# A change to a kernel

A Trainium2 kernel in Tile. Each change is traced through the code before it is run; then its result is given, and at the end why.

## The inputs

From the reference program:

~~~python
D_MODEL = 1024
BATCH = 1
SEQ = 512
DEPTH = 1
DEC_BATCH = 1
DEC_SEQ = 2048
PAST_LEN = 128
POOL_WINDOWS = (2, 4, 8, 16)
POOL_GROUPS = len(POOL_WINDOWS)
POOL_WIDTH = D_MODEL // 2
POOL_GROUP_DIM = POOL_WIDTH // POOL_GROUPS
N_HEADS = 8
QK_NOPE_DIM = 64
QK_ROPE_DIM = 32
QK_HEAD_DIM = QK_NOPE_DIM + QK_ROPE_DIM
V_HEAD_DIM = 64
Q_LORA_RANK = 256
KV_LORA_RANK = 128
ATTN_WIDTH = N_HEADS * V_HEAD_DIM
MIX_WIDTH = POOL_WIDTH + ATTN_WIDTH
IN_PROJ_WIDTH = POOL_WIDTH + Q_LORA_RANK + KV_LORA_RANK + QK_ROPE_DIM
Q_BLOCK = 128
ROPE_THETA = 10000.0
D_FF = 2816
CONV_WIDTH = 3
EPS = 1e-6
kernel_name = 'hymba_pool_mla_convffn_encoder'
_drawn_inputs = setup_inputs
def setup_inputs(seed: int = 0) -> dict:
    key = jax.random.key(seed)
    ks = jax.random.split(key, 20)
    f32 = jnp.float32
    def normal(k, shape, scale):
        return jax.random.normal(k, shape, f32) * scale
    def gain(k, shape):
        return 1.0 + 0.02 * jax.random.normal(k, shape, f32)
    return {
        'x_prompt': normal(ks[0], (BATCH, SEQ, D_MODEL), 1.0),
        'x_sample': normal(ks[1], (DEC_BATCH, DEC_SEQ, D_MODEL), 1.0),
        'norm_mix_g': gain(ks[2], (DEPTH, D_MODEL)),
        'w_in': normal(ks[3], (DEPTH, D_MODEL, IN_PROJ_WIDTH), D_MODEL ** -0.5),
        'q_norm_g': gain(ks[4], (DEPTH, Q_LORA_RANK)),
        'w_uq': normal(ks[5], (DEPTH, Q_LORA_RANK, N_HEADS * QK_HEAD_DIM), Q_LORA_RANK ** -0.5),
        'kv_norm_g': gain(ks[6], (DEPTH, KV_LORA_RANK)),
        'w_ukv': normal(ks[7], (DEPTH, KV_LORA_RANK, N_HEADS * (QK_NOPE_DIM + V_HEAD_DIM)), KV_LORA_RANK ** -0.5),
        'w_pool': normal(ks[8], (DEPTH, POOL_GROUPS, POOL_GROUP_DIM, POOL_GROUP_DIM), POOL_GROUP_DIM ** -0.5),
        'pool_scale': gain(ks[9], (DEPTH, POOL_WIDTH)),
        'w_out': normal(ks[10], (DEPTH, MIX_WIDTH, D_MODEL), MIX_WIDTH ** -0.5),
        'norm_ffn_g': gain(ks[11], (DEPTH, D_MODEL)),
        'w_up': normal(ks[12], (DEPTH, D_MODEL, 2 * D_FF), D_MODEL ** -0.5),
        'conv_w': normal(ks[13], (DEPTH, CONV_WIDTH, 2 * D_FF), CONV_WIDTH ** -0.5),
        'conv_b': normal(ks[14], (DEPTH, 2 * D_FF), 0.02),
        'w_down': normal(ks[15], (DEPTH, D_FF, D_MODEL), D_FF ** -0.5),
        'final_norm_g': gain(ks[16], (D_MODEL,)),
    }
def setup_inputs(seed=0):
    import zlib
    import numpy as np
    out = dict(_drawn_inputs(seed))
    spreads = {}
    factors = {'norm_mix_g': 4.712,
     'q_norm_g': 8.0,
     'kv_norm_g': 8.0,
     'pool_scale': 4.962,
     'norm_ffn_g': 13.149,
     'conv_b': 13.503,
     'final_norm_g': 8.164}
    for name, (base, spread) in spreads.items():
        noise = np.random.default_rng([zlib.crc32(name.encode()), seed]).standard_normal(out[name].shape)
        drawn = base * np.exp(spread * noise) if base else spread * noise
        out[name] = jnp.asarray(drawn.astype(out[name].dtype))
    for name, factor in factors.items():
        out[name] = (out[name] * factor).astype(out[name].dtype)
    return out
~~~

## The kernel

This version passes the check below. Parts that the changes do not touch are left out, as marked.

~~~python
import math
from contextlib import ExitStack
import numpy as np
import concourse.bass as bass
import concourse.tile as tile
from concourse import bass_isa, mybir
from concourse.masks import make_identity
from concourse._compat import with_exitstack
F16 = mybir.dt.float16
F32 = mybir.dt.float32
F32R = mybir.dt.float32r
I32 = mybir.dt.int32
AF = mybir.ActivationFunctionType
ALU = mybir.AluOpType
AX = mybir.AxisListType
PSUM = bass.MemoryType.PSUM
DRAM = bass.MemoryType.DRAM
P = 128
D = 1024
KT = D // P
POOL_W = 512
QL = 256
KVL = 128
RD = 32
HR = RD // 2
ND = 64
QKD = ND + RD
H = 8
ZW = POOL_W + QL + KVL + RD
LATW = ZW - POOL_W
EPS = 1e-6
WINDOWS = (2, 4, 8, 16)
HALO = 8
CT = 256
NT = CT // P
LN_SHIFT = math.log(2.0 ** 14)
SCORE_SCALE = 1.0 / math.sqrt(QKD)
VW = 130
def pow2(e):
    return float(2.0 ** e)
@with_exitstack
def encoder(ctx, tc, ins, outs, seq_names=("x_prompt", "x_sample")):
# ... lines 43 to 48 left out
        seqs.append(dict(x=ins[name][0], y=out[0], S=s, base=base, name=name))
        base += s
    NTOK = base
    DFF = ins["w_down"].shape[1]
    NF = DFF // P
    cpool = ctx.enter_context(tc.tile_pool(name="const", bufs=1))
    dram = ctx.enter_context(tc.tile_pool(name="dram", bufs=1, space=DRAM))
    def tp(name, bufs, side="left", **kw):
        return tc.tile_pool(name=name, bufs=bufs, side=side, reuse_waits="tile", **kw)
    def small(shape, name, dt=F32, p=cpool, **kw):
        return p.tile(shape, dt, name=name, **kw)
    ident = small([P, P], "ident")
# ... lines 61 to 67 left out
    def pow2_scale(m, k, p=cpool, bufs=None):
# ... lines 69 to 75 left out
        c = p.tile([P, n], F32, name=f"p2c{i}", tag=tags[0], bufs=bufs)
        s = p.tile([P, n], F32, name=f"p2s{i}", tag=tags[1], bufs=bufs)
        inv = p.tile([P, n], F32, name=f"p2i{i}", tag=tags[2], bufs=bufs)
# ... lines 79 to 84 left out
    def mul(name, a, b, k=1.0, p=cpool):
        o = p.tile(list(a.shape), F32, name=name)
        if b.shape[-1] == 1:
            dve.tensor_scalar(out=o, in0=a, scalar1=b[:, 0:1], scalar2=k, op0=ALU.mult, op1=ALU.mult)
        else:
            dve.scalar_tensor_tensor(out=o, in0=a, scalar=k, in1=b, op0=ALU.mult, op1=ALU.mult)
        return o
    def recip(name, a, k=1.0, p=cpool):
        o = p.tile(list(a.shape), F32, name=name)
        if k != 1.0:
            dve.tensor_scalar(out=o, in0=a, scalar1=1.0 / k, scalar2=None, op0=ALU.mult)
            dve.reciprocal(o, o)
        else:
            dve.reciprocal(o, a)
        return o
    def split(hi, lo, src, scale=1.0):
        splits((hi, lo, src, scale))
    def splits(*parts):
        for hi, _, src, scale in parts:
            if isinstance(scale, float):
                act.activation(hi, src, AF.Copy, scale=scale)
            else:
                act.activation(hi, src, AF.Identity, scale=scale)
        for hi, lo, src, scale in parts:
            if isinstance(scale, float) and scale == 1.0:
                dve.tensor_tensor(out=lo, in0=src, in1=hi, op=ALU.subtract)
            else:
                dve.scalar_tensor_tensor(out=lo, in0=src, scalar=scale, in1=hi, op0=ALU.mult, op1=ALU.subtract)
    def scale_in_place(src, scale):
        dve.tensor_scalar(out=src, in0=src, scalar1=scale, scalar2=None, op0=ALU.mult)
    def split_by_pool(hi, lo, src, scale):
        if scale is not None:
            scale_in_place(src, scale)
        act.activation(hi, src, AF.Copy)
        pool.tensor_tensor(out=lo, in0=src, in1=hi, op=ALU.subtract)
    def rsqrt_steps(p, t, name):
        n = t.shape[-1]
        r = p.tile([P, n], F32, name=f"r_{name}", tag=f"rs_r{n}")
        pool.tensor_tensor(out=r, in0=t, in1=neg_half[:, :n], op=ALU.pow)
        yield r
        a = p.tile([P, n], F32, name=f"ra_{name}", tag=f"rs_a{n}")
        dve.tensor_tensor(out=a, in0=r, in1=r, op=ALU.mult)
        dve.scalar_tensor_tensor(out=a, in0=a, scalar=-0.5, in1=t, op0=ALU.mult, op1=ALU.mult)
        dve.scalar_tensor_tensor(out=r, in0=a, scalar=1.5, in1=r, op0=ALU.add, op1=ALU.mult)
        yield r
    def rsqrt_newton(p, t, name, mid=None):
        steps = rsqrt_steps(p, t, name)
        next(steps)
        if mid:
            mid()
        return next(steps)
    for s in seqs:
        S = s["S"]
        n = s["name"]
        s["qn"] = dram.tile([P, 2, 4, S], F16, name=f"qn_{n}")
        s["qr"] = dram.tile([P, 2, 2, S], F16, name=f"qr_{n}")
        s["kn"] = dram.tile([P, 2, 4, S], F16, name=f"kn_{n}")
        s["kr"] = dram.tile([RD, 2, S], F16, name=f"kr_{n}")
        s["mp"] = dram.tile([P, 2, 4, S], F16, name=f"mp_{n}")
        s["ma"] = dram.tile([S, 512], F32, name=f"ma_{n}")
        s["x1"] = dram.tile([S, D], F32, name=f"x1_{n}")
        s["h2"] = dram.tile([S, 2 * D], F16, name=f"h2_{n}")
    THREE = ((0, 0), (0, 1), (1, 0))
# ... lines 148 to 150 left out
    V = vpool.tile([P, NTOK // P, H, VW], F16, name="V")
# ... lines 152 to 154 left out
    def load_head(s, h):
        S = s["S"]
        i = 0 if s is seqs[0] else 1
        kt = kq[i].tile([QKD, 2, S], F16, name=f"K_{s['base']}_{h}", tag="K")
        qt = kq[i].tile([QKD, 2, S], F16, name=f"Q_{s['base']}_{h}", tag="Q")
# ... lines 160 to 174 left out
    NC = len(chunks)
    with tp("wA", 1) as wA, tp("pA", 2) as pA, tc.manual_schedule():
        rope_row = wA.tile([P, max(s["S"] for s in seqs) // P, 2 * 16], F32, name="rope_row")
        w_in_s = wA.tile([P, KT, 2, ZW], F16, name="w_in_s")
        w_uq_s = wA.tile([P, 2, 2, 768], F16, name="w_uq_s")
        w_k_s = wA.tile([P, 2, 512], F16, name="w_k_s")
        w_v_s = wA.tile([P, 2, 512], F16, name="w_v_s")
        w_pl_s = wA.tile([P, 4, 2, P], F16, name="w_pl_s")
        gs = small([P, 19], "gs")
        edge = wA.tile([P, 4, 2 * HALO], F32, name="edge")
        def load_x(k):
# ... lines 186 to 189 left out
            ch["xt"] = pA.tile([P, NT, D], F32, name=f"x_{ch['id']}", tag="xt")
# ... lines 191 to 195 left out
            ch["rc"] = pA.tile([P, 2, CT], F32, name=f"rc_{ch['id']}", tag="rc", bufs=3)
            if k > 0:
                nc.sync.dma_start(ch["rc"], ins["rope_col"][:, :, a0:a0 + CT])
        def norm_sq(p, src, name, xn, steps=None):
            ssq = p.tile([P, NT], F32, name=f"ssq_{name}", tag="ssq")
            for t in range(NT):
                if steps:
                    next(steps)
                if xn is src:
                    junk = p.tile([P, D], F32, name=f"junk_{name}{t}", tag="junk", bufs=1)
                else:
                    junk = xn[:, t, :]
                act.activation(junk, src[:, t, :], AF.Square, accum_out=ssq[:, t:t + 1])
            return ssq
        def norm_ap(*a):
            for _ in norm_steps(*a):
                pass
# ... lines 213 to 225 left out
        def norm_rows(p, src, name, xn):
            norm_ap(p, src, name, xn, norm_sq(p, src, name, xn))
        def norm_T(ps, xn, hT, name, kp, g0):
            tpt = ps.tile([P, 2, CT], F32, name=f"tp_{name}{kp}", tag="mm" if ps is psM else "tp")
            for j in range(2):
                k = 2 * kp + j
                for t in range(NT):
                    pe.transpose(tpt[:, j, t * P:(t + 1) * P], xn[:, t, k * P:(k + 1) * P], ident)
            splits(*((hT[:, k, 0, :], hT[:, k, 1, :], tpt[:, k % 2, :], gs[:, g0 + k:g0 + k + 1])
                     for k in (2 * kp, 2 * kp + 1)))
# ... lines 236 to 243 left out
        w_lat_r = rawL.tile([P, KT, LATW], F32, name="w_lat_r")
        w_up_r = rawU.tile([P, KT, POOL_W], F32, name="w_up_r")
        w_uq_r = raw.tile([P, 2, H * QKD], F32, name="w_uq_r")
        w_ukv_r = raw.tile([P, H, 2, 64], F32, name="w_ukv_r")
        w_pl_r = raw.tile([P, 4, P], F32, name="w_pl_r")
        grow = raw.tile([23, P], F32, name="grow")
        crow = raw.tile([2 * NF, 4, P], F32, name="crow")
        am = raw.tile([P, 16], F32, name="am")
        amp = raw.tile([P, 8], F32, name="amp")
# ... lines 253 to 274 left out
        load_x(2)
        def amax(col, src, axis=AX.X, dst=None):
            d = am if dst is None else dst
            dve.tensor_reduce(d[:, col:col + 1], src, axis=axis, op=ALU.max, apply_absolute_value=True)
        def all_max(a, b):
            pool.partition_all_reduce(amr[:, a:b], am[:, a:b], channels=P, reduce_op=bass_isa.ReduceOp.max)
        gps = psL.tile([P, LATW], F32, name="gps", tag="lat")
        pe.transpose(gps[:, :23], grow, ident[:23, :23])
        def s1a(k):
            if k < NC:
                norm_rows(pA, chunks[k]["xt"], chunks[k]["id"], chunks[k]["xt"])
# ... lines 286 to 289 left out
        def w_lat_max(k):
            amax(k, w_lat_r[:, 2 * k:2 * k + 2, :], AX.XY, dst=amp)
# ... lines 292 to 306 left out
        def s1b(k, kp):
            if k >= NC:
                return
            ch = chunks[k]
            if kp == 0:
                ch["hT"] = pA.tile([P, KT, 2, CT], F16, name=f"hT_{ch['id']}", tag="hT")
            norm_T(psM if k <= 1 else psA, ch["xt"], ch["hT"], ch["id"], kp, 0)
        sw, _ = pow2_scale(amr[:, 4:5], 15)
        def split_lat(k):
            split(w_in_s[:, k, 0, POOL_W:ZW], w_in_s[:, k, 1, POOL_W:ZW], w_lat_r[:, k, :], sw[:, 0:1])
        def splits_lat():
            for kp in range(4):
                s1b(0, kp)
                split_lat(2 * kp)
                split_lat(2 * kp + 1)
                if kp in (2, 3):
                    yield
# ... lines 324 to 334 left out
        def lat(k, ts, hook=None):
            ch = chunks[k]
            hT = ch["hT"]
            if ts[0] == 0:
                ch["ssq2"] = pA.tile([P, NT * 2], F32, name=f"ssq2_{ch['id']}", tag="ssq2")
                ch["kr"] = pA.tile([P, NT, RD], F32, name=f"kr_{ch['id']}", tag="kr")
                ch["lps"] = []
            for t in ts:
                if k == 1:
                    lp = psM.tile([P, 512], F32, name=f"lp_{ch['id']}{t}", tag="mm")[:, 0:LATW]
                else:
                    lp = psL.tile([P, LATW], F32, name=f"lp_{ch['id']}{t}", tag="lat")
# ... lines 347 to 354 left out
            for t in ts:
                lp = ch["lps"][t]
                for j, (c0, c1) in enumerate(((0, QL), (QL, QL + KVL))):
                    junk = pA.tile([P, D], F32, name=f"junkl_{ch['id']}{t}{j}", tag="junk", bufs=1)
# ... lines 359 to 362 left out
        def lat_norm(k):
# ... lines 364 to 369 left out
            latn = pA.tile([P, NT, QL + KVL], F32, name=f"latn_{id_}", tag="latn")
# ... lines 371 to 376 left out
            krr = pA.tile([P, NT, RD], F32, name=f"krr_{id_}", tag="krr")
            kt_ = pA.tile([P, NT, RD], F32, name=f"kt_{id_}", tag="krt")
# ... lines 379 to 387 left out
        def split_up(a, b):
            for k in range(a, b):
                hi, lo = (w_in_s[:, k, i, 0:POOL_W] for i in range(2))
                if k % 2:
                    split_by_pool(hi, lo, w_up_r[:, k, :], None)
                else:
                    split(hi, lo, w_up_r[:, k, :], swu[:, 0:1])
# ... lines 395 to 407 left out
        cps = psA.tile([P, 512], F32, name="cps", tag="tp")[:, 0:8 * NF].rearrange("p (k f) -> p k f", k=4)
# ... lines 409 to 427 left out
        def upool(k, m):
            ch = chunks[k]
            if m == 0:
                ch["u"] = pA2.tile([P, 4, CT + 2 * HALO], F32, name=f"u_{ch['id']}", tag="u")
            u = ch["u"]
            mp, j = divmod(m, 2)
            if j == 0:
                ch["ups"] = psM.tile([P, 2, CT], F32, name=f"ups_{ch['id']}{mp}", tag="mm")
# ... lines 436 to 444 left out
        def lat_T(k, part):
            ch = chunks[k]
            id_, latn, s, a0 = ch["id"], ch["latn"], ch["s"], ch["a0"]
            if part == 0:
                ch["lT"] = pA2.tile([P, 3, 2, CT], F16, name=f"lT_{id_}", tag="lT", bufs=2)
            lT = ch["lT"]
            t_ = psA.tile([P, 2, CT], F32, name=f"tl_{id_}{part}", tag="tp")
# ... lines 452 to 457 left out
            krT = pA2.tile([RD, 2, CT], F16, name=f"krT_{id_}", tag="krT", bufs=1)
# ... lines 459 to 464 left out
        def keys_values(k, part):
            ch = chunks[k]
            id_, lT, s, a0 = ch["id"], ch["lT"], ch["s"], ch["a0"]
            if part == 0:
                ks = pA2.tile([P, 2, 4, CT], F16, name=f"ks_{id_}", tag="ks", bufs=1)
                for mp in range(2):
                    kps = psM.tile([P, 2, CT], F32, name=f"kps_{id_}{mp}", tag="mm")
# ... lines 472 to 479 left out
            for t in range(NT):
                vps = psM.tile([P, 512], F32, name=f"vps_{id_}{t}", tag="mm")
# ... lines 482 to 485 left out
        def queries(k):
            ch = chunks[k]
            id_, lT, s, a0 = ch["id"], ch["lT"], ch["s"], ch["a0"]
            qs = pA2.tile([P, 2, 4, CT], F16, name=f"qs_{id_}", tag="qs", bufs=1)
            qrs = pA2.tile([P, 2, 2, CT], F16, name=f"qrs_{id_}", tag="qrs", bufs=1)
            def qmm(c0, nm):
                qps = psM.tile([P, 2, CT], F32, name=f"qps_{nm}", tag="mm")
                for j in range(2):
                    n = 0
                    for kk in range(2):
                        for a, b in THREE:
                            pe.matmul(qps[:, j, :], w_uq_s[:, kk, a, c0 + j * P:c0 + (j + 1) * P], lT[:, kk, b, :],
                                      start=n == 0, stop=n == 5)
                            n += 1
                return qps
            qa = pA2.tile([P, 2, CT], F32, name=f"qa_{id_}", tag="qa", bufs=1)
            qb = pA2.tile([P, 2, CT], F32, name=f"qb_{id_}", tag="qb", bufs=1)
# ... lines 503 to 514 left out
        def pool_sums(k, u, eng):
            ch = chunks[k]
            c, last, id_ = ch["c"], ch["last"], ch["id"]
            W = CT + 2 * HALO
            bufs_ = [pA2.tile([P, 4, W], F32, name=f"s{id_}_{j}", tag=f"s{j}", bufs=1) for j in range(2)]
# ... lines 520 to 534 left out
            for cond, a, e in ((c == 0, 0, 0), (last, CT - HALO, HALO)):
                if cond:
                    for j in range(2):
                        tmp = pA2.tile([P, 2, HALO], F32, name=f"e{id_}_{j}_{e}", tag="edget", bufs=4)
# ... lines 539 to 549 left out
            pls = pA2.tile([P, 2, 4, CT], F16, name=f"pls_{id_}", tag="pls", bufs=1)
# ... lines 551 to 554 left out
        def pool_mix(k):
            ch = chunks[k]
            id_, s, a0, pls = ch["id"], ch["s"], ch["a0"], ch["pls"]
            ms = pA2.tile([P, 2, 4, CT], F16, name=f"ms_{id_}", tag="ms", bufs=1)
            for gp in range(2):
                mps = psM.tile([P, 2, CT], F32, name=f"mps_{id_}_{gp}", tag="mm")
                for j in range(2):
                    g = 2 * gp + j
                    for i, (a, b) in enumerate(THREE):
                        pe.matmul(mps[:, j, :], w_pl_s[:, g, a, :], pls[:, b, g, :], start=i == 0, stop=i == 2)
                split(ms[:, 0, 2 * gp:2 * gp + 2, :], ms[:, 1, 2 * gp:2 * gp + 2, :], mps, pow2(-22))
            nc.sync.dma_start(s["mp"][:, :, :, a0:a0 + CT], ms)
# ... lines 567 to 581 left out
        def sums(n=99):
            for _ in range(n):
                if cur_sum[0] is None:
                    if not to_sum:
                        return
                    x = to_sum.pop(0)
                    cur_sum[0] = (x, pool_sums(x, chunks[x]["u"], pool if x in (0, 1, NC - 1) else dve))
                x, g = cur_sum[0]
                if next(g, 1) == 1:
                    cur_sum[0] = None
                    to_mix.append(x)
                    return
        def mix():
            while to_mix:
                pool_mix(to_mix.pop(0))
# ... lines 597 to 623 left out
        def split_uq(k):
            src = uq_v[:, k]
            hi, lo = (w_uq_s[:, k, i, :] for i in range(2))
            split(v(hi, 0, 512, ND), v(lo, 0, 512, ND), src[:, :, 0:ND], swq[:, 0:1])
            splits(*((v(hi, c, c + P, HR), v(lo, c, c + P, HR), src[:, :, r:r + HR], swqb[:, 0:1])
                     for c, r in ((512, ND), (512 + P, ND + HR))))
# ... lines 630 to 727 left out
    w_o = wC.tile([P, 9, D], F32, name="w_o")
    iswo = wC.tile([P, 1], F32, name="iswo")
    f2 = wC.tile([P, 8], F32, name="f2")
    def w_o_part(m, part):
        return w_o[:, m, part * 512:part * 512 + 512].bitcast(F16)
    def prep_w_out(raw):
        am2 = raw.tile([P, 17], F32, name="am2", bufs=1)
# ... lines 735 to 750 left out
        amr2 = raw.tile([P, 1], F32, name="amr2", bufs=1)
# ... lines 752 to 759 left out
    def split_w_out(m, n=2):
        w = D // n
        for j in range(n):
            c = slice(j * w, j * w + w)
            split(w_o_part(m, 0)[:, c], w_o_part(m, 1)[:, c], w_o[:, m + 1, c], f2[:, m:m + 1])
            yield
    pCa = out_ctx.enter_context(tp("pCa", 2))
    psS_cm = ExitStack()
    psS = psS_cm.enter_context(tp("psS", 6, space=PSUM))
    def c_load_m(k):
        if k >= NC:
            return
        ch = chunks[k]
        s, a0, id_ = ch["s"], ch["a0"], "C" + ch["id"]
        ch["ot"] = pCa.tile([P, NT, 512], F32, name=f"ot_{id_}", tag="ot")
        nc.sync.dma_start(ch["ot"], s["ma"][a0:a0 + CT, :].rearrange("(t p) c -> p t c", p=P))
        ch["mpt"] = pCa.tile([P, 2, 4, CT], F16, name=f"mpt_{id_}", tag="mpt")
        nc.sync.dma_start(ch["mpt"], s["mp"][:, :, :, a0:a0 + CT])
    def c_oT(k, mp, n=2, ps=None):
# ... lines 779 to 782 left out
        if mp == 0:
            ch["mat"] = pCa.tile([P, 2, 4, CT], F16, name=f"mat_{id_}", tag="mat")
        mat = ch["mat"]
        if ps is None:
            ps = psY.tile([P, 2, CT], F32, name=f"tpo_{id_}{mp}", tag="tp")
# ... lines 788 to 792 left out
    def c_mm(ch, t, nn, m, ps):
        for i, (a, b) in enumerate(THREE):
            pe.matmul(ps, ch["mpt" if m < 4 else "mat"][:, a, m % 4, t * P:(t + 1) * P],
                      w_o_part(m, b)[:, nn * 512:(nn + 1) * 512],
                      start=m == 0 and i == 0, stop=m == 7 and i == 2)
    with tp("pB", 2) as pB, tp("psX", 1, "right", space=PSUM) as psX, \
         tp("psT", 1, "right", space=PSUM) as psT, tc.manual_schedule():
        kq[1] = pB
        ones_f = pB.tile([P, 256], F32, name="ones_f", tag="mr2")
        dve.memset(ones_f, 1.0)
        ones2 = pB.tile([P, P], F32R, name="ones2", bufs=1)
        dve.tensor_copy(ones2, ones_f[:, 0:P])
        p3 = pB.tile([P, 2, 4, 32], F32, name="p3", bufs=1)
        dve.memset(p3, 0.0)
        units = []
        for s in seqs:
            S = s["S"]
# ... lines 810 to 823 left out
        def bank(name):
            nbank[0] += 1
            return (psS if nbank[0] % 7 else psT).tile([P, 512], F32, name=name, tag="st")
# ... lines 827 to 841 left out
        def st_max(i, b):
            u = units[i]
            w = u["w"]
            t0, t1 = u["banks"][b]
            st = u["st"][b]
            if t1 - t0 == 4:
                if b == 0:
                    u["mx4"] = pB.tile([P, 4, P], F32, name=f"mx4_{i}", tag="mx4")
                dve.tensor_reduce(u["mx4"][:, b, :], st.rearrange("p (t q) -> p q t", q=w), axis=AX.X, op=ALU.max)
            elif b:
                for t in range(2):
                    dve.tensor_tensor(out=u["mx"][:, :w], in0=st[:, t * w:(t + 1) * w], in1=u["mx"][:, :w], op=ALU.max)
            else:
                u["mx"] = pB.tile([P, 256], F32, name=f"mx_{i}", tag="mx")
                dve.tensor_reduce(u["mx"][:, :w], st[:, :(t1 - t0) * w].rearrange("p (t q) -> p q t", q=w), axis=AX.X,
                                  op=ALU.max)
        def st_fold(i):
            u = units[i]
            if len(u["banks"]) == 4:
                u["mx"] = pB.tile([P, 256], F32, name=f"mx_{i}", tag="mx")
                dve.tensor_reduce(u["mx"][:, 0:P], u["mx4"].rearrange("p b q -> p q b"), axis=AX.X, op=ALU.max)
        def side_tile(i):
            if ("x", i) not in state:
                state["x", i] = psX.tile([P, 512], F32, name=f"x_{i}", tag="x")
            return state["x", i]
        def st_T(i):
            u = units[i]
            xp = side_tile(i - 1)
            old = units[i - 1 - LAG]["nq"] if i > LAG else 1
            u["alone"] = u["nq"] > 1 or old > 1
            u["mrp"] = xp[:, 512 - u["w"]:] if u["alone"] else xp[:, 129:129 + P]
            xp = u["xp"] = xp[:, 512 - u["w"]:]
            for j in range(u["nq"]):
                pe.matmul(xp[:, j * P:(j + 1) * P], u["mx"][:, j * P:(j + 1) * P], ident, is_transpose=True,
                          start=u["alone"], stop=True, skip_group_check=True)
        def st_redT(i):
            u = units[i]
            nq = u["nq"]
            mc = pB.tile([P, 2], F32, name=f"mc_{i}", tag="mc")
            m = mc[:, 0:nq]
            dve.tensor_reduce(m, u["xp"][:, :nq * P].rearrange("p (j k) -> p j k", j=nq), axis=AX.X, op=ALU.max)
            hi, lo = p3[:, 0:nq, :, 0], p3[:, 0:nq, :, 1]
            mb = m.rearrange("p (j o) -> p j o", o=1).to_broadcast([P, nq, 4])
            dve.tensor_scalar(out=hi.bitcast(I32), in0=mb.bitcast(I32), scalar1=-4096, scalar2=None,
                              op0=ALU.bitwise_and)
            for j in range(nq):
                dve.tensor_scalar(out=lo[:, j], in0=mb[:, j], scalar1=p3[:, j, 0, 0:1], scalar2=None,
                                  op0=ALU.subtract)
        def st_rep(i):
            u = units[i]
            nq, w = u["nq"], u["w"]
            for j in range(nq):
                pe.matmul(u["mrp"][:, j * P:(j + 1) * P], p3[:, j].rearrange("p a b -> p (a b)"), ident,
                          is_transpose=True, start=u["alone"], stop=True, skip_group_check=True)
            mr = pB.tile([P, 256], F32R, name=f"mr2_{i}", tag="mr2")
            act.activation(mr[:, :w], u["mrp"][:, :w], AF.Copy, scale=-1.0)
            u["mr"] = mr
        def st_r1(i, b):
            u = units[i]
            w = u["w"]
            t0, t1 = u["banks"][b]
            n = t1 - t0
            r = slice(32 * b, 32 * b + 2)
            pe.matmul(u["st"][b][:, :n * w].rearrange("p (t q) -> p t q", q=w), ones2[r, :],
                      u["mr"][r, :w].rearrange("p (o q) -> p o q", o=1).to_broadcast([2, n, w]), start=False,
                      stop=True, skip_group_check=True, tile_position=(32 * b, 0))
        def cols(u, b):
            t0, t1 = u["banks"][b]
            return slice(t0 * u["w"], t1 * u["w"])
        def st_exp(i, b):
            u = units[i]
            if b == 0:
                u["pf"] = pB.tile([P, 2048], F32, name=f"pf_{i}", tag="pf")
            c = cols(u, b)
            act.activation(u["pf"][:, c], u["st"][b][:, :c.stop - c.start], AF.Exp, bias=ln_shift[:, 0:1],
                           scale=cs[:, 0:1])
        def st_hi(i, b):
            u = units[i]
            if "ph" not in u:
                u["ph"] = pB.tile([P, 2048], F16, name=f"ph_{i}", tag="ph", bufs=3)
                u["pl"] = pB.tile([P, 2048], F16, name=f"pl_{i}", tag="pl", bufs=3)
            c = cols(u, b)
            if b == 2 and len(u["banks"]) == 4:
                c = slice(c.start, cols(u, 3).stop)
            if b in (1, 2):
                dve.tensor_copy(u["ph"][:, c], u["pf"][:, c])
            elif b == 0:
                act.activation(u["ph"][:, c], u["pf"][:, c], AF.Copy)
        def st_lo(i, b):
            u = units[i]
            c = cols(u, b)
            pool.tensor_tensor(out=u["pl"][:, c], in0=u["pf"][:, c], in1=u["ph"][:, c], op=ALU.subtract)
        def st_pv(i, part):
            u = units[i]
            s, h, nq, nkt, w = u["s"], u["h"], u["nq"], u["nkt"], u["w"]
            if part == 0:
                op = side_tile(i + LAG) if units[min(i + LAG + 1, NU - 1)]["nq"] == 1 else bank(f"op_{i}")
                u["op"] = op[:, :2 * 129].rearrange("p (j c) -> p j c", j=2)
            op = u["op"]
            k0 = s["base"] // P
            jobs = [(j, t) for j in range(nq) for t in range(nkt)]
            n = len(jobs)
            parts = PARTS
            for j, t in jobs[parts[part] * n // 16:parts[part + 1] * n // 16]:
                c0 = t * w + j * P
# ... lines 947 to 949 left out
        def st_out(i):
# ... lines 951 to 955 left out
            if key not in state:
                state[key] = pB.tile([P, 4, VW], F32, name=f"t_{i}", tag="tacc")
# ... lines 958 to 962 left out
        def st_out2(i):
# ... lines 964 to 968 left out
            if (qi + nq) % 4 == 0 or (qi + nq) * P == s["S"]:
                n = qi % 4 + nq
                ri = pB.tile([P, 4], F32, name=f"ri_{i}", tag="ri")
                dve.reciprocal(ri[:, :n], tt[:, :n, 128])
                okey = ("o", s["base"], h // 2, grp)
                if h % 2 == 0:
                    state[okey] = pB.tile([P, 4, P], F32, name=f"o_{i}", tag="opair", bufs=5)
# ... lines 976 to 983 left out
        NU = len(units)
        prep = prep_w_out(pB)
        LAG = 2
        PARTS = [0, 10, 16]
        ps_first = {}
        def c_mm2(t, m):
            for nn in range(2):
                if (t, nn) not in ps_first:
                    ps_first[t, nn] = psS.tile([P, 512], F32, name=f"ps_C0{t}{nn}", tag="st")
                c_mm(chunks[0], t, nn, m, ps_first[t, nn])
        def run(fn, k, *a):
            if 0 <= k < NU:
                fn(k, *a)
        def some(fn, k, bs):
            if 0 <= k < NU:
                for b in bs:
                    if b < len(units[k]["banks"]):
                        fn(k, b)
        step = dict(
            r=lambda i: some(st_r1, i, range(4)),
            e=lambda i: some(st_exp, i, range(4)),
            e0=lambda i: some(st_exp, i, range(3)),
            e1=lambda i: some(st_exp, i, [3]),
            A=lambda i: run(st_pv, i - LAG, 0),
            P=lambda i: run(st_pv, i - LAG, 1),
            L=lambda i: some(st_scores, i + 1, [3]),
            a=lambda i: some(st_scores, i + 2, [0]),
            b=lambda i: some(st_scores, i + 2, [1]),
            c=lambda i: some(st_scores, i + 2, [2]),
            t=lambda i: some(st_scores, i + 3, [0]),
            u=lambda i: some(st_scores, i + 3, [1]),
            v=lambda i: some(st_max, i + 3, [0]),
            w=lambda i: some(st_max, i + 3, [1]),
            M=lambda i: some(st_max, i + 1, [3]),
            x=lambda i: some(st_max, i + 2, [0]),
            y=lambda i: some(st_max, i + 2, [1]),
            z=lambda i: some(st_max, i + 2, [2]),
            N=lambda i: run(st_fold, i + 1),
            f=lambda i: some(st_hi, i, [1]),
            h=lambda i: some(st_hi, i, [0]),
            i=lambda i: some(st_hi, i, [2]),
            l0=lambda i: some(st_lo, i, [0]),
            l1=lambda i: some(st_lo, i, [1]),
            l2=lambda i: some(st_lo, i, [2]),
            l3=lambda i: some(st_lo, i, [3]),
            T=lambda i: run(st_T, i + 1),
            d=lambda i: run(st_redT, i + 1),
            R=lambda i: run(st_rep, i + 1),
            o=lambda i: run(st_out, i - LAG),
            q=lambda i: run(st_out2, i - LAG - 1))
        START = ["a b x y", "a b T d t x u y R", "r e T d t R x y u f l1 h l0",
                 "r e T d t R x y u f l1 h l0", "r e T d A P R x y f l1 h l0 o q"]
        ORDER2 = "r e T d a b x R f l1 y h A P q o l0 c z"
        ORDER = "r e0 A L M N P o e1 a T d f l1 b R i c h l0 l2 l3 x y z q"
        for i in range(-2, NU):
            whole = units[min(max(i, 0) + 1, NU - 1)]["nq"] == 1
            for x in (START[i + 2] if i + 2 < len(START) else ORDER if whole else ORDER2).split():
                step[x](i)
            if i >= NU // 4 and i % 4 in (0, 1):
                next(prep, None)
            if i == NU - 8:
                for _ in prep:
                    pass
# ... lines 1047 to 1049 left out
        for i in range(NU, NU + LAG):
# ... lines 1051 to 1055 left out
            if m == 1:
                for mp in range(2):
                    c_oT(0, mp, 2, psS.tile([P, 512], F32, name=f"tpo_C0{mp}", tag="st")
# ... lines 1059 to 1069 left out
    CMAX = 512
    BMAX = max(sum(n for _, _, n in b) for b in downs)
    NCH = max(len(b) for b in ups + downs)
    NTM = CMAX // P
    PIECES = [(p0, min(8, NF - p0)) for p0 in range(0, NF, 8)]
# ... lines 1075 to 1081 left out
    sF = pE.tile([P, 2 * NF], F32, name="sF", bufs=1)
    sD = pE.tile([P, KT], F32, name="sD", bufs=1)
    isD = pE.tile([P, KT], F32, name="isD", bufs=1)
    invG = pE.tile([P, NF], F32, name="invG", bufs=1)
    i2 = pE.tile([P, 1], F32, name="i2", bufs=1)
    for s in seqs:
        if s["S"] > CMAX:
            s["ue"] = pE.tile([P, 2 * NF], F32, name=f"ue_{s['name']}", bufs=1)
    cw = ctab[:, 0:3, :]
    G_ = [None]
    h2, nxt = [], []
    def load_h2(bi, ci):
        if ci >= len(ups[bi]):
            return
        s, a, n = ups[bi][ci]
        last = a + n == s["S"]
        hi = a + n + (not last)
        t = pH.tile([P, 2 * KT, CMAX], F16, name=f"h2_{bi}_{ci}", tag="hy")
        m = -(-(hi - a) // 16) * 16
        a0 = min(a, s["S"] - m)
        for k in (0, KT):
            nc.sync.dma_start_transpose(t[:, k:k + KT, 0:m], s["h2"][a0:a0 + m, k * P:(k + KT) * P])
        h2.append((t.rearrange("p (k r) t -> p k r t", r=2)[:, :, :, a - a0:hi - a0], hi - a, a == 0, last))
    def h2_ready(ci, k):
        if ci >= len(ups[0]):
            return False
        s, a, n = ups[0][ci]
        return (s["base"] + min(a + n, s["S"] - 1)) // CT <= k
    def load_up(bi, f):
        raws = []
        for side in range(2):
            col = f + side * NF
            wr = pW.tile([P, KT, P], F32, name=f"wr_{bi}_{f}_{side}", tag="wr")
            nc.sync.dma_start(wr, w_up[:, :, col * P:(col + 1) * P])
            raws.append(wr)
        return raws
    sF2 = sF.rearrange("p (s f) -> p s f", s=2)
    cw2 = cw.rearrange("p k (s f) -> p k s f", s=2)
    def prep_up(bi, f, raws, ws):
        if bi == 0:
            am = pE.tile([P, 2], F32, name=f"wam_{f}", tag="wam")
            for side, wr in enumerate(raws):
                dve.tensor_reduce(am[:, side:side + 1], wr, axis=AX.XY, op=ALU.max, apply_absolute_value=True)
            ar = pE.tile([P, 2], F32, name=f"war_{f}", tag="war")
# ... lines 1126 to 1132 left out
        for side, wr in enumerate(raws):
            col = f + side * NF
            w = pW.tile([P, KT, 2, P], F16, name=f"ws_{bi}_{f}_{side}", tag="ws", bufs=4)
# ... lines 1136 to 1138 left out
    def up_chunk(bi, f, ci, ws, h2, gm, hook=None):
# ... lines 1140 to 1142 left out
        for side in range(2):
            col = f + side * NF
            ps = psU_[0].tile([P, 512], F32, name=f"up_{bi}_{f}_{ci}_{side}", tag="u")
# ... lines 1146 to 1153 left out
            c = pE.tile([P, CMAX], F32, name=f"c_{bi}_{f}_{ci}_{side}", tag=f"c{side}",
# ... lines 1155 to 1173 left out
    def up_scale(bi, f, gm):
        gmx = pE.tile([P, 1], F32, name=f"gmx_{bi}_{f}", tag="gmx")
        dve.tensor_reduce(gmx, gm[:, :len(ups[bi])], axis=AX.X, op=ALU.max)
        sG, iG = pow2_scale(gmx, 15, p=pE)
        dve.tensor_copy(invG[:, f:f + 1], iG)
        return sG
    def up_split(bi, f, ci, sG, gf):
        o = sum(x[2] for x in ups[bi][:ci])
        n = ups[bi][ci][2]
        split(G_[0][:, f, 0, o:o + n], G_[0][:, f, 1, o:o + n], gf[:, :n], sG[:, 0:1])
    def up_done(bi, f, gm, gfs):
        sG = up_scale(bi, f, gm)
        for ci, gf in enumerate(gfs):
            up_split(bi, f, ci, sG, gf)
    def g_scale(bi, nm, f0, f1, rr):
        imx = pE.tile([P, 1], F32, name=f"imx{nm}_{bi}", tag="imx")
        dve.tensor_reduce(imx, invG[:, f0:f1], axis=AX.X, op=ALU.max)
        imr = pE.tile([P, 1], F32, name=f"imr{nm}_{bi}", tag=f"imr{nm}")
        pool.partition_all_reduce(imr, imx, channels=P, reduce_op=bass_isa.ReduceOp.max)
        sM = pE.tile([P, 1], F32, name=f"sM{nm}_{bi}", tag="sM")
        dve.reciprocal(sM, imr)
        dve.tensor_scalar(out=rr[:, f0:f1], in0=invG[:, f0:f1], scalar1=sM[:, 0:1], scalar2=None, op0=ALU.mult)
        return imr
    def load_down(bi, d):
        raws = []
        for pi, (p0, pn) in enumerate(PIECES):
            wr = pW.tile([P, 8, P], F32, name=f"wd_{bi}_{d}_{pi}", tag="wr")
            nc.sync.dma_start(wr[:, :pn, :], w_dn[:, p0:p0 + pn, d * P:(d + 1) * P])
            raws.append(wr)
        return raws
    def max_down(d, raws):
        am = pE.tile([P, 4], F32, name=f"dam_{d}", tag="dam")
        for pi, (p0, pn) in enumerate(PIECES):
            dve.tensor_reduce(am[:, pi:pi + 1], raws[pi][:, :pn, :], axis=AX.XY, op=ALU.max, apply_absolute_value=True)
        am1 = pE.tile([P, 1], F32, name=f"dam1_{d}", tag="dam1")
        dve.tensor_reduce(am1, am[:, :len(PIECES)], axis=AX.X, op=ALU.max)
        ar = pE.tile([P, 1], F32, name=f"dar_{d}", tag="dar")
        pool.partition_all_reduce(ar, am1, channels=P, reduce_op=bass_isa.ReduceOp.max)
        return ar
    def scale_down(d, ar):
        sc, inv = pow2_scale(ar, 15, p=pE)
        dve.tensor_copy(sD[:, d:d + 1], sc)
        dve.tensor_copy(isD[:, d:d + 1], inv)
    def split_down(bi, d, raws, rr, f0, f1, out):
        if f0 >= f1:
            return
        fs = pE.tile([P, NF], F32, name=f"fs_{bi}_{d}_{f0}", tag="fs")
        dve.tensor_scalar(out=fs[:, f0:f1], in0=rr[:, f0:f1], scalar1=sD[:, d:d + 1], scalar2=None, op0=ALU.mult)
        for f in range(f0, f1):
            pi, fi = divmod(f, 8)
            if fi == 0:
                out.append(pW.tile([P, 8, 2, P], F16, name=f"wds_{bi}_{d}_{pi}", tag="ws", bufs=4))
            w = out[pi]
            split(w[:, fi, 0, :], w[:, fi, 1, :], raws[pi][:, fi, :], fs[:, f:f + 1])
    def down_mm(bi, d, ci, w, f0, f1, acc, hooks=()):
        s, a, n = downs[bi][ci]
        o = sum(x[2] for x in downs[bi][:ci])
        for f in range(f0, f1):
            part = int(f == NF - 1)
            if f in (0, NF - 1):
                acc[part] = psU_[0].tile([P, 512], F32, name=f"dn{part}_{bi}_{d}_{ci}", tag="u")
            if f in hooks:
                run_post()
            for x, y in THREE:
                pe.matmul(acc[part][:, :n], w[f // 8][:, f % 8, x, :], G_[0][:, f, y, o:o + n],
                          start=f in (0, NF - 1) and (x, y) == (0, 0), stop=f >= NF - 2 and (x, y) == (1, 0))
    def down_sum(bi, d, ci, acc, ysc):
        n = downs[bi][ci][2]
        yt = pE.tile([P, CMAX], F32, name=f"yt_{bi}_{d}_{ci}", tag="c0")
        act.activation(yt[:, :n], acc[0][:, :n], AF.Identity, scale=ysc[0][:, 0:1])
        dve.scalar_tensor_tensor(out=yt[:, :n], in0=acc[1][:, :n], scalar=ysc[1][:, 0:1], in1=yt[:, :n],
                                 op0=ALU.mult, op1=ALU.add)
        return yt
    def down_post(bi, d, ci, yt, ys, ssq):
        nt = downs[bi][ci][2] // P
        yp = psY.tile([P, 4, P], F32, name=f"yp_{bi}_{d}_{ci}", tag="tp")
# ... lines 1250 to 1259 left out
    def gained(y, d, eng):
        g = fng[:, d * P:(d + 1) * P].rearrange("p (o c) -> p o c", o=1).to_broadcast([P, y.shape[1], P])
        eng.tensor_tensor(out=y, in0=y, in1=g, op=ALU.mult)
    post = []
    def run_post():
        if post:
            bi, d, ci, yt, ys, ssq = post.pop(0)
            down_post(bi, d, ci, yt, ys, ssq)
            if d == KT - 1 and bi + 1 < len(blocks):
                load_h2(bi + 1, ci)
    def final_norm(bi, ci, ys, ssq):
# ... lines 1271 to 1273 left out
        sq = pE.tile([P, NTM], F32, name=f"sq_{bi}_{ci}", tag="sq")
# ... lines 1275 to 1278 left out
        parts = 2 if end else 1
# ... lines 1280 to 1290 left out
    with tp("pC", 2) as pC, tc.manual_schedule():
# ... lines 1292 to 1294 left out
        def c_load(k):
            if k >= NC:
                return
            ch = chunks[k]
            s, a0, id_ = ch["s"], ch["a0"], "C" + ch["id"]
            if k > 1:
                c_load_m(k)
            ch["xt"] = pC.tile([P, NT, D], F32, name=f"xt_{id_}", tag="xt", bufs=3)
            nc.sync.dma_start(ch["xt"], s["x"][a0:a0 + CT, :].rearrange("(t p) d -> p t d", p=P))
        def c_add(ch, t, ps):
            xt = ch["xt"]
            for nn in range(2):
                c = slice(nn * 512, (nn + 1) * 512)
                dve.scalar_tensor_tensor(out=xt[:, t, c], in0=ps[t, nn], scalar=iswo[:, 0:1], in1=xt[:, t, c],
                                         op0=ALU.mult, op1=ALU.add)
        def c_norm(k):
# ... lines 1311 to 1314 left out
            xn = pC.tile([P, NT, D], F32, name=f"xn_{id_}", tag="xn", bufs=1)
# ... lines 1316 to 1319 left out
            rows = pC.tile([P, NT, KT, 2, P], F16, name=f"rows_{id_}", tag="rows")
# ... lines 1321 to 1327 left out
        gB = pC.tile([P, D], F32, name="gB", bufs=1)
# ... lines 1329 to 1331 left out
        for k in range(NC):
# ... lines 1333 to 1343 left out
            else:
                pss = {(t, nn): psS.tile([P, 512], F32, name=f"ps_C{k}{t}{nn}", tag="st")
# ... lines 1346 to 1370 left out
        gm = pE.tile([P, NCH], F32, name="gm_0_0", tag="gm")
# ... lines 1372 to 1375 left out
    with tp("pG", 1) as pG, tc.manual_schedule():
        G_[0] = pG.tile([P, NF, 2, BMAX], F16, name="G")
        fng = pG.tile([P, D], F32, name="fng")
        nc.scalar.dma_start(fng, ins["final_norm_g"].rearrange("(o d) -> o d", o=1).to_broadcast([P, D]))
        def run_all(g):
            for _ in g:
                pass
        for bi, (up, dn) in enumerate(blocks):
            nb = len(up)
            rr = pE.tile([P, NF], F32, name=f"rr_{bi}", tag="rr")
            for f in range(NF):
# ... lines 1387 to 1391 left out
                else:
                    gm = pE.tile([P, NCH], F32, name=f"gm_{bi}_{f}", tag="gm")
# ... lines 1394 to 1429 left out
            for ci, (s, a, n) in enumerate(dn):
                t = pH.tile([P, NTM, D], F32, name=f"y_{bi}_{ci}", tag="hy")
                nc.sync.dma_start(t[:, :n // P, :], s["x1"][a:a + n, :].rearrange("(t p) d -> p t d", p=P))
                ys.append(t)
                ssq.append(pE.tile([P, NTM, KT], F32, name=f"ssq_{bi}_{ci}", tag=f"fssq{ci}", bufs=1))
            h2.clear()
            for d in range(KT):
                w, dws = dws, []
                ysc = []
                for nm, im in (("A", imA), ("B", imB)):
                    y_ = pE.tile([P, 1], F32, name=f"ysc{nm}_{bi}_{d}", tag=f"ysc{nm}")
# ... lines 1441 to 1505 left out
def shape_constants(S):
# ... lines 1507 to 1511 left out
    col = np.stack([np.tile(cos.T, (H, 1)), np.tile(sin.T, (H, 1))], axis=1) * np.float32(2.0 ** -20)
# ... lines 1513 to 1518 left out
_INS = ["x_prompt", "x_sample", "norm_mix_g", "w_in", "q_norm_g", "w_uq", "kv_norm_g", "w_ukv", "w_pool", "pool_scale",
        "w_out", "norm_ffn_g", "w_up", "conv_w", "conv_b", "w_down", "final_norm_g"]
def build(arrays):
    import concourse.bacc as bacc
    nc = bacc.Bacc("TRN2", target_bir_lowering=False, num_devices=1)
    aps = {k: nc.dram_tensor(f"in_{k}", v.shape, mybir.dt.from_np(v.dtype), kind="ExternalInput").ap()
           for k, v in arrays.items()}
    outs = [nc.dram_tensor(f"out_{i}", arrays[k].shape, F32, kind="ExternalOutput").ap()
            for i, k in enumerate(("x_prompt", "x_sample"))]
    with tile.TileContext(nc) as tc:
        encoder(tc, aps, outs)
    return nc
def kernel(**inputs):
    from concourse.bass_utils import run_bass_kernel_spmd
    arrays = {k: np.ascontiguousarray(inputs[k]) for k in _INS}
    arrays.update(shape_constants(max(arrays["x_prompt"].shape[1], arrays["x_sample"].shape[1])))
    nc = build(arrays)
    r = run_bass_kernel_spmd(nc, [{f"in_{k}": v for k, v in arrays.items()}], core_ids=[0])
    return tuple(r.results[0][f"out_{i}"] for i in range(2))
~~~

## The check

Each version is built for the chip and then run in the instruction-level simulator with its race detector on. The run must end, and the outputs must be finite and agree with the reference within bounds. A version can fail by a data race, a semaphore race, a deadlock, NaN or inf, wrong values, a read of memory that it has not written, or a refusal by the build. The simulator fills memory that was never written with NaN and refuses most reads of bytes that still belong to an earlier tile. Tile gives a tile its slot at its first write; tiles of one tag take their slots in the order in which the code first writes them, while other ready work may be reordered; a deadlock over slots is found when the kernel is built. The race detector takes semaphore waits and drains, with what follows from them, as order. Queue order serves between TensorE's matmuls and transposes, except in the row-tile case below; on another engine it does not order a compute instruction's write after an earlier compute instruction's read, whatever the distance. It also counts as data races, when nothing orders them, two engines on one PSUM bank and 32-partition quadrant, reads included; two matmuls from different row tiles of one tiling mode into one bank and quadrant; and two Pool instructions in which different Q7 cores both read or both write the same 16 partitions, the cores being counted from each operand's start partition. A wait on an engine's compute instruction covers its earlier compute instructions. Most reads of SBUF or PSUM bytes last written under another tensor's name are refused, padding included.

## Change 1, to the kernel above

~~~diff
--- before.py
+++ after.py
@@ -846,8 +846,11 @@
             st = u["st"][b]
             if t1 - t0 == 4:
                 if b == 0:
-                    u["mx4"] = pB.tile([P, 4, P], F32, name=f"mx4_{i}", tag="mx4")
-                dve.tensor_reduce(u["mx4"][:, b, :], st.rearrange("p (t q) -> p q t", q=w), axis=AX.X, op=ALU.max)
+                    u["mx3"] = pB.tile([P, P, 3], F32, name=f"mx3_{i}", tag="mx3")
+                if b == 3:
+                    u["mx2"] = pB.tile([P, P], F32, name=f"mx2_{i}", tag="mx2")
+                dve.tensor_reduce(u["mx2"] if b == 3 else u["mx3"][:, :, b], st.rearrange("p (t q) -> p q t", q=w),
+                                  axis=AX.X, op=ALU.max)
             elif b:
                 for t in range(2):
                     dve.tensor_tensor(out=u["mx"][:, :w], in0=st[:, t * w:(t + 1) * w], in1=u["mx"][:, :w], op=ALU.max)
@@ -859,27 +862,26 @@
             u = units[i]
             if len(u["banks"]) == 4:
                 u["mx"] = pB.tile([P, 256], F32, name=f"mx_{i}", tag="mx")
-                dve.tensor_reduce(u["mx"][:, 0:P], u["mx4"].rearrange("p b q -> p q b"), axis=AX.X, op=ALU.max)
+                dve.tensor_reduce(u["mx"][:, 0:P], u["mx3"], axis=AX.X, op=ALU.max)
         def side_tile(i):
             if ("x", i) not in state:
                 state["x", i] = psX.tile([P, 512], F32, name=f"x_{i}", tag="x")
             return state["x", i]
         def st_T(i):
             u = units[i]
-            xp = side_tile(i - 1)
-            old = units[i - 1 - LAG]["nq"] if i > LAG else 1
-            u["alone"] = u["nq"] > 1 or old > 1
-            u["mrp"] = xp[:, 512 - u["w"]:] if u["alone"] else xp[:, 129:129 + P]
-            xp = u["xp"] = xp[:, 512 - u["w"]:]
-            for j in range(u["nq"]):
-                pe.matmul(xp[:, j * P:(j + 1) * P], u["mx"][:, j * P:(j + 1) * P], ident, is_transpose=True,
-                          start=u["alone"], stop=True, skip_group_check=True)
+            xp = u["xp"] = side_tile(i - 1)[:, 256:512]
+            parts = [u["mx"][:, j * P:(j + 1) * P] for j in range(u["nq"])]
+            if u["nq"] == 1:
+                parts.append(u["mx2"])
+            for j, part in enumerate(parts):
+                pe.matmul(xp[:, j * P:(j + 1) * P], part, ident, is_transpose=True, start=True, stop=True,
+                          skip_group_check=True)
         def st_redT(i):
             u = units[i]
             nq = u["nq"]
             mc = pB.tile([P, 2], F32, name=f"mc_{i}", tag="mc")
             m = mc[:, 0:nq]
-            dve.tensor_reduce(m, u["xp"][:, :nq * P].rearrange("p (j k) -> p j k", j=nq), axis=AX.X, op=ALU.max)
+            dve.tensor_reduce(m, u["xp"].rearrange("p (j k) -> p j k", j=nq), axis=AX.X, op=ALU.max)
             hi, lo = p3[:, 0:nq, :, 0], p3[:, 0:nq, :, 1]
             mb = m.rearrange("p (j o) -> p j o", o=1).to_broadcast([P, nq, 4])
             dve.tensor_scalar(out=hi.bitcast(I32), in0=mb.bitcast(I32), scalar1=-4096, scalar2=None,
@@ -891,10 +893,10 @@
             u = units[i]
             nq, w = u["nq"], u["w"]
             for j in range(nq):
-                pe.matmul(u["mrp"][:, j * P:(j + 1) * P], p3[:, j].rearrange("p a b -> p (a b)"), ident,
-                          is_transpose=True, start=u["alone"], stop=True, skip_group_check=True)
+                pe.matmul(u["xp"][:, j * P:(j + 1) * P], p3[:, j].rearrange("p a b -> p (a b)"), ident,
+                          is_transpose=True, start=True, stop=True, skip_group_check=True)
             mr = pB.tile([P, 256], F32R, name=f"mr2_{i}", tag="mr2")
-            act.activation(mr[:, :w], u["mrp"][:, :w], AF.Copy, scale=-1.0)
+            act.activation(mr[:, :w], u["xp"][:, :w], AF.Copy, scale=-1.0)
             u["mr"] = mr
         def st_r1(i, b):
             u = units[i]
@@ -921,11 +923,11 @@
                 u["ph"] = pB.tile([P, 2048], F16, name=f"ph_{i}", tag="ph", bufs=3)
                 u["pl"] = pB.tile([P, 2048], F16, name=f"pl_{i}", tag="pl", bufs=3)
             c = cols(u, b)
-            if b == 2 and len(u["banks"]) == 4:
-                c = slice(c.start, cols(u, 3).stop)
-            if b in (1, 2):
+            if len(u["banks"]) == 4:
+                c = slice(c.start, cols(u, b + 1).stop)
+            if b:
                 dve.tensor_copy(u["ph"][:, c], u["pf"][:, c])
-            elif b == 0:
+            else:
                 act.activation(u["ph"][:, c], u["pf"][:, c], AF.Copy)
         def st_lo(i, b):
             u = units[i]
@@ -935,7 +937,7 @@
             u = units[i]
             s, h, nq, nkt, w = u["s"], u["h"], u["nq"], u["nkt"], u["w"]
             if part == 0:
-                op = side_tile(i + LAG) if units[min(i + LAG + 1, NU - 1)]["nq"] == 1 else bank(f"op_{i}")
+                op = side_tile(i + LAG) if nq == 1 else bank(f"op_{i}")
                 u["op"] = op[:, :2 * 129].rearrange("p (j c) -> p j c", j=2)
             op = u["op"]
             k0 = s["base"] // P
@@ -1002,8 +1004,6 @@
         step = dict(
             r=lambda i: some(st_r1, i, range(4)),
             e=lambda i: some(st_exp, i, range(4)),
-            e0=lambda i: some(st_exp, i, range(3)),
-            e1=lambda i: some(st_exp, i, [3]),
             A=lambda i: run(st_pv, i - LAG, 0),
             P=lambda i: run(st_pv, i - LAG, 1),
             L=lambda i: some(st_scores, i + 1, [3]),
@@ -1018,10 +1018,9 @@
             x=lambda i: some(st_max, i + 2, [0]),
             y=lambda i: some(st_max, i + 2, [1]),
             z=lambda i: some(st_max, i + 2, [2]),
-            N=lambda i: run(st_fold, i + 1),
-            f=lambda i: some(st_hi, i, [1]),
-            h=lambda i: some(st_hi, i, [0]),
-            i=lambda i: some(st_hi, i, [2]),
+            F=lambda i: run(st_fold, i + 2),
+            h=lambda i: run(st_hi, i, 0),
+            f=lambda i: run(st_hi, i, len(units[i]["banks"]) // 2) if i >= 0 else None,
             l0=lambda i: some(st_lo, i, [0]),
             l1=lambda i: some(st_lo, i, [1]),
             l2=lambda i: some(st_lo, i, [2]),
@@ -1033,11 +1032,13 @@
             q=lambda i: run(st_out2, i - LAG - 1))
         START = ["a b x y", "a b T d t x u y R", "r e T d t R x y u f l1 h l0",
                  "r e T d t R x y u f l1 h l0", "r e T d A P R x y f l1 h l0 o q"]
-        ORDER2 = "r e T d a b x R f l1 y h A P q o l0 c z"
-        ORDER = "r e0 A L M N P o e1 a T d f l1 b R i c h l0 l2 l3 x y z q"
+        ORDER2 = "r e A P o T d a b x R f l1 y h q l0 c z F"
+        TURN = "r e A L a P M x T d o b h f R y l0 l1 c z F q"
+        ORDER = "r e A L a P M x T d o b h R y l0 l1 c z F f l2 l3 q"
         for i in range(-2, NU):
-            whole = units[min(max(i, 0) + 1, NU - 1)]["nq"] == 1
-            for x in (START[i + 2] if i + 2 < len(START) else ORDER if whole else ORDER2).split():
+            now, then = (units[min(max(k, 0), NU - 1)]["nq"] for k in (i, i + 1))
+            order = START[i + 2] if i + 2 < len(START) else ORDER if now == 1 else TURN if then == 1 else ORDER2
+            for x in order.split():
                 step[x](i)
             if i >= NU // 4 and i % 4 in (0, 1):
                 next(prep, None)
~~~

### Trace

1. The diff in order.
- `st_max`: `mx4` [P,4,P] becomes `mx3` [P,P,3] (banks 0-2, stride 3) plus `mx2` [P,P] (bank 3), in pool pB.
- `st_fold`: reduces `mx3` only.
- `side_tile` itself is unchanged. `st_T`, `st_redT` and `st_rep` use columns 256:512 of the psX bank, with two transposes when nq is 1 and `start=True` throughout; `mrp` and `alone` go.
- `st_hi`: bank pairs for four-bank units.
- `st_pv`: the output goes to the side tile only if `nq == 1`, else to `bank(...)`, tag "st" of psS (6 slots) or psT (1 slot).
- `step`: `e0`, `e1`, `N` and `i` go; `F`, `h` and `f` are new.
- Orders: new ORDER2, TURN and ORDER.

2. Units. The prompt has S=512, nq=2, w=256 and 4 key tiles, so 2 banks per unit and 8·2=16 units (0-15). The sample has nq=1, w=128 and 16 key tiles, so 4 banks per unit and units 16-143. START covers i=-2..2, ORDER2 i=3..14, TURN i=15 (`now` 2, `then` 1), ORDER i=16 onward. The unit list's construction is left out; START's `a b x y` and the two-bank branch of `st_max` fit this reading.

3. Are `mx3` and `mx2` written before they are read? Unit 16: at i=14, `x`, `y`, `z` write mx3[:,:,0..2], then `F` folds into `mx`. At i=15 `M` writes `mx2`, and `T` follows. Unit 17: `x y z F` at i=15, `M T` at i=16. Last: unit 143 gets `x y z F` at i=141 and `M T` at i=142. Shapes: input [P,128,4] reduces to [P,128]; mx3 [P,128,3] reduces to [P,128]. Bytes per slot are 1536+512, equal to the old 2048. For two-bank units `F` does nothing, because `len(u["banks"]) == 4` is false. Closed.

4. Does `start=True` in the shared psX bank destroy the output sum? The Trainium skill's PSUM page says first_mm clears written bits across the bank and the written quadrants, not data. For i≥18 the sum of unit i-2 is in side_tile(i), and `T` for unit i+1 uses side_tile(i) as well. ORDER has `A L a P M x T d o`: both parts of the sum precede the transposes on the TensorE queue, so no accumulating matmul follows the clear. The data survive until `o`. With nq=1 only j=0 is produced by `jobs`, columns 0:129, clear of 256:512. The matmul's flags at lines 947-949 are left out. Nothing breaks here.

5. Does `st_redT` read unwritten columns? With nq=2 two transposes fill 256 columns and j=2 splits them. With nq=1 the two parts are `mx[:, :P]` and `mx2`, again 256, reduced as one row. `st_rep` then overwrites columns 0:128 (or 256), and ACT reads exactly `:w`. Tile orders the engines on this bank. Sound.

6. `st_hi` and `st_lo`: four banks give `h` columns 0:1024 and `f` (b=2) 1024:2048. ORDER has `h ... l0 l1 ... f l2 l3`, so each part precedes its readers. Two banks give `f` b=1 and `h` b=0; ORDER2 has `f l1 ... h ... l0`, TURN has `h f ... l0 l1`. `f` guards `i >= 0`. No gap.

7. The tag "st" banks remain, since units 13, 14 and 15 now take a `bank` during TURN and ORDER, where `st_pv` formerly used the side tile for them. `bank` adds one to `nbank[0]` and takes psT when the count is a multiple of 7, else psS. The initial value is in a left-out line; 0 is taken here, with one call per score bank.
- START: units 0-4 take counts 1-10; `A` at i=2 takes 11.
- i=3..13 take three each (op and two scores): 12..44.
- i=14: op12=45, 16_0=46, 16_1=47, 16_2=48.
- i=15 (TURN): op13=49 (psT), 16_3=50, 17_0=51, 17_1=52, 17_2=53.

8. Is there a slot for 17_2 (53) at `c` of TURN? It is a psS tile. Live in psS are 46, 47, 48, 50 (unit 16, whose `r` and `e` come at i=16) and 51, 52 (unit 17): six of six. `o` has freed op13, but that slot is psT's, and 53 may not use it. The earliest release is `e` of unit 16, which needs `st_r1` of unit 16. That accumulates onto the banks with TensorE and stands after `c` in the code. Under `tc.manual_schedule()` with TensorE in written order, the scores of 17_2 wait for `e(16)`, `e(16)` waits for `r(16)`, and `r(16)` waits behind 17_2. That is a cycle.

9. Does this depend on the assumed initial count? At i=16: op14=54, 17_3=55, 18_0=56, 18_1=57, 18_2=58. At i=17: op15=59, 18_3=60, 19_0=61, 19_1=62, 19_2=63. Each `c` leaves seven score banks live, so only the freed op slot can serve, and it must be in the same pool as the new tile. With start 0, 58 fits, but 63 asks for psT, held by 18_0 (56) until `e(18)`: a second cycle. For other starts, a psT residue of 0, 2, 3, 4 or 5 fails among 53/49, 58/54 and 63/59; only 1 and 6 pass.

10. Does the same count reject the kernel before the change? There ORDER2 calls `a b ... A ... c`, and op13 goes to the side tile. Counts: 16_0=45, 16_1=46, op12=47, 16_2=48, 16_3=49 (psT), 17_0=50, 17_1=51, 17_2=52. At 52 psS holds 45, 46, 48, 50, 51, five of six, op12 being free. It fits, so the count agrees with a passing kernel and the fault belongs to the new placement of op13.

11. ORDER2's earlier banks: op1=12 reuses 2_0, freed at i=2; 5_1=14 reuses 3_0, freed by `e(3)` just before. Those hold. In steady ORDER from i=20, seven live banks precede `e`, and `L a b c` follow it, which also holds.

12. Weighing: values, bits and reads close. The slot cycle at `c` of TURN is met when the kernel is built, before any run. It rests on TensorE keeping the written order in the manual section and on the unseen initial count; a scheduler that moved `r(16)` ahead would escape. The forecast is a deadlock over the score banks at the turn from two-bank to four-bank units.

Verdict before the run: it deadlocks (chance of passing: 25 in 100).

### Result

The version deadlocked.

~~~text
DeadlockException: Deadlock detected!
Tile st_17_2_5377 (needed by I-5378, InstMatmult from kernel.py::839) is waiting for a slot of tag 'st' of pool 'psS' (bufs=6); all of that tag's slots are held by st_16_0_5234, st_16_1_5247, st_16_2_5277, st_16_3_5309, st_17_0_5322, st_17_1_5354.
If the tiles on a line above must be live at the same time, raise bufs= for their tag or give some of them another tag.
  line 1536, in kernel: nc = build(arrays)
  line 1529, in build: with tile.TileContext(nc) as tc:
~~~

## Trying a fix

Step 8 found it: `st_17_2` needs psS, whose six slots hold `st_16_0` to `st_16_3`, `st_17_0` and `st_17_1`, with psT spent on op13. Units 13 to 15 belong in the side tile; their columns 256:258 meet the transposes, so `o` must precede `T`.

~~~diff
--- before.py
+++ after.py
@@ -938,5 +938,5 @@
             s, h, nq, nkt, w = u["s"], u["h"], u["nq"], u["nkt"], u["w"]
             if part == 0:
-                op = side_tile(i + LAG) if nq == 1 else bank(f"op_{i}")
+                op = side_tile(i + LAG) if units[min(i + LAG + 1, NU - 1)]["nq"] == 1 else bank(f"op_{i}")
                 u["op"] = op[:, :2 * 129].rearrange("p (j c) -> p j c", j=2)
             op = u["op"]
@@ -1034,6 +1034,6 @@
                  "r e T d t R x y u f l1 h l0", "r e T d A P R x y f l1 h l0 o q"]
         ORDER2 = "r e A P o T d a b x R f l1 y h q l0 c z F"
-        TURN = "r e A L a P M x T d o b h f R y l0 l1 c z F q"
-        ORDER = "r e A L a P M x T d o b h R y l0 l1 c z F f l2 l3 q"
+        TURN = "r e A L a P M x o T d b h f R y l0 l1 c z F q"
+        ORDER = "r e A L a P M x o T d b h R y l0 l1 c z F f l2 l3 q"
         for i in range(-2, NU):
             now, then = (units[min(max(k, 0), NU - 1)]["nq"] for k in (i, i + 1))
~~~

From unit 16 on only score banks take counts, so the seven live at each `c` are consecutive: six in psS and one in psT, whatever the initial count. The two-query outputs end at column 258, and `o` reads them before `T` overwrites 256 and 257. `T` now waits for `o`, whose inputs all stand earlier, so no cycle appears. The left-out matmul flags and the tail remain a modest risk. Chance of passing: 86 in 100.

The patched version passed the check.

The run confirms that the banks fit and the values hold; the patched version was not run on a chip. The patch cures the fault for the check. It gives back the new `nq == 1` test and, in ORDER, puts `T` behind `o` for every unit, though only units 14 and 15 bring two-query sums there. The swap was not tested alone. The forecast rested on left-out matmul flags and tail lines.

## Why change 1 failed

The rule comes from `bank` and the pools' `bufs`: every seventh call goes to psT's one slot and the rest to psS's six, so seven live banks fit only when exactly one of their calls is a multiple of seven. Seven consecutive calls always give that. Before the change, the outputs of units 13 to 15 took no call, and `o` stood before `T` in the order of those steps.

On a chip. The build stops while the instructions are being ordered, so no program exists and nothing reaches a chip.

The trace in hindsight. Steps 7 and 8 decided it, naming the bank, the six holders and the release that is missing. One slip, in step 1: "`F`, `h` and `f` are new". The old dictionary already had `h` and `f`; only `F` is a new key, and the other two are redefined. Steps 7 to 9 guessed the initial count and one call per score bank; the holders fit that count modulo 7. TensorE keeping the written order, the doubt of step 12, is borne out by the stop. The second cycle of step 9, at call 63, was not reached. The patched version lacks it, since units 13 to 15 take no bank and the seven live score banks have consecutive calls.

To carry over. When a change adds, removes or moves a call of a counter that deals tiles to two pools in turn, list the live tiles by call number at each request and check each pool separately, above all where one unit shape gives way to another; a slot freed in the other pool does not help.
